# Modulated convolution module, feed-forward and attention layers over 512 tokens

A Trainium2 kernel in Tile, and a series of changes to it. Each change is traced through the code, then its result is given.

Most matrix products take their operands as a high and a low part and issue three matmuls per block into PSUM, through `mm3`. All PSUM tiles share one tag `ps` with eight buffers, and most SBUF tiles share one tag `g` with 48. Most modulation vectors come from generators in `b.bg`, which `tick` advances a step at a time between other work; once a chunk's products are summed, `mod_end` waits in `late` for `DELAY` ticks before it takes a `ps` tile. The convolution splits its 31 taps over diagonal matmuls, the scalar engine, Pool and the vector engine, and a LayerNorm on transposed PSUM tiles (`ln_stat`, `ln_norm`, `ln_put`) then feeds `down8`. Tile places the semaphores, and a slot is reused only after the last access to its earlier tile.

## The kernel

This version passes the check below. Parts that the changes do not touch are left out, as marked.

~~~python
from contextlib import ExitStack
import itertools
import math
import concourse.bass as bass
import concourse.tile as tile
from concourse import mybir
from concourse._compat import with_exitstack
F32 = mybir.dt.float32
F32R = mybir.dt.float32r
BF16 = mybir.dt.bfloat16
I32 = mybir.dt.int32
AF = mybir.ActivationFunctionType
ALU = mybir.AluOpType
AX = mybir.AxisListType
PSUM = bass.MemoryType.PSUM
DRAM = bass.MemoryType.DRAM
S = 512
D = 1024
NT = 4
DFF = 2816
NF = DFF // 128
CW = 31
EPS = 1e-6
NEG = -1e30
SENT = -3.0e38
THR = [0, 1, 2, 3, 4, 5, 6, 7, 8, 9, 10, 11, 12, 13, 14, 15,
       16, 19, 21, 24, 27, 31, 35, 40, 46, 52, 59, 67, 77, 87, 99, 113]
LINIT = 0.8 - 0.6 * math.exp(-0.3 * 1)
PE_TAPS = [7, 9, 3, 6, 21, 14, 18, 22]
POOL_TAPS = [1, 3, 6, 4, 4, 2, 3, 0]
ACT_TAPS = [0, 1, 5, 4, 4, 0, 3, 0]
START_PAIRS = 3
START_POOL = False
START_GROUPS = [(0, 1), (1, 1), (2, 2), (4, 2), (6, 2)]
DELAY = 12
CONV_MOD = (2, 3)
FFN_MOD = ()
FFN_RATE = 2
TICKS = [2, 3, 2, 2, 1, 1, 1, 1]
INS = ['x', 'mod_w', 'mod_b', 'norm_g', 'cm_b2', 'lam', 'rel_bias', 'positions_2', 'rel_bias_2', 'final_norm_g_2']
class Pair:
    def __init__(self, his, los):
        self.his, self.los = his, los
    def hi(self, k, a=0, b=S):
        return self.his[k // 2][:, k % 2, a:b]
    def lo(self, k, a=0, b=S):
        return self.los[k // 2][:, k % 2, a:b]
class Builder:
    def __init__(self, ctx, tc, t):
        self.tc, self.nc, self.t = tc, tc.nc, t
        E = ctx.enter_context
        self.gp = E(tc.tile_pool(name="g", bufs=48))
        self.cp = E(tc.tile_pool(name="c", bufs=1))
        self.smp = E(tc.tile_pool(name="sm", bufs=24))
        self.pp = E(tc.tile_pool(name="ps", bufs=8, space=PSUM))
        self.dp = E(tc.tile_pool(name="dr", bufs=1, space=DRAM))
        self.uid = 0
        self.pieces = {}
        self.specs, self.aux, _ = piece_list()
        self.n_dma = self.n_split = self.n_got = 0
        self.la, self.ld = 3, 5
        self.bg = []
        self.late = []
        self.delay = DELAY
        self.bgrate = 0
        self.hi_dve = 0
        self.lo_pool = False
        self.branch = False
    def nm(self, p):
        self.uid += 1
        return f"{p}{self.uid}"
    def G(self, shape, dt=F32, n="g"):
        return self.gp.tile(shape, dt, tag="g", name=self.nm(n))
    def C(self, shape, dt=F32, n="c"):
        return self.cp.tile(shape, dt, tag=self.nm("ct"), name=self.nm(n))
    def SM(self, w, dt=F32, n="sm"):
        return self.smp.tile([128, w], dt, tag="sm", name=self.nm(n))
    def PS(self, shape=None, n="ps", dt=F32):
        return self.pp.tile(shape or [128, 512], dt, tag="ps", name=self.nm(n))
    def wap(self, off, shape):
        k, n = shape[1], shape[2]
        return self.t['w_all'][off:off + 128 * k * n].rearrange("(p k n) -> p k n", p=128, k=k)
    def _dma(self):
        i = self.n_dma
        key, shape, off = self.specs[i]
        raw = self.G(shape, n="wr")
        self.nc.sync.dma_start(out=raw, in_=self.wap(off, shape))
        self.pieces[i] = raw
        self.n_dma += 1
    def _split(self):
        i = self.n_split
        while self.n_dma <= i:
            self._dma()
        raw = self.pieces[i]
        shape = self.specs[i][1]
        hi, lo = self.G(shape, F32R, n="wh"), self.G(shape, F32R, n="wl")
        if self.hi_dve and i % self.hi_dve == 0:
            self.nc.vector.tensor_copy(hi, raw)
        else:
            self.nc.scalar.copy(hi, raw)
        (self.nc.gpsimd if self.lo_pool else self.nc.vector).tensor_tensor(out=lo, in0=raw, in1=hi, op=ALU.subtract)
        self.pieces[i] = (hi, lo)
        self.n_split += 1
    def ahead(self, n=None):
        while self.n_split < min(self.n_got + (self.la if n is None else n), len(self.specs)):
            self._split()
        while self.n_dma < min(self.n_got + self.ld, len(self.specs)):
            self._dma()
    def get(self, key):
        i = self.n_got
        assert self.specs[i][0] == key, (self.specs[i][0], key)
        self.n_got += 1
        self.ahead()
        self.tick()
        return self.pieces.pop(i)
    def tick(self, n=None):
        for _ in range(self.bgrate if n is None else n):
            if self.late and self.late[0][1] <= 0:
                try:
                    next(self.late[0][2])
                except StopIteration:
                    self.late.pop(0)
            for e in self.late:
                e[1] -= 1
            while self.bg:
                try:
                    next(self.bg[0][1])
                    break
                except StopIteration:
                    self.bg.pop(0)
    def finish(self, tag):
        while any(b[0] == tag for b in self.bg):
            t, g = self.bg.pop(0)
            for _ in g:
                pass
        while any(e[0] == tag for e in self.late):
            for _ in self.late.pop(0)[2]:
                pass
    def col(self, name):
        a, n = COLS[name]
        return self.colt[:, a:a + n]
    def rstd(self, ss, n, w=1):
        sd = self.SM(w)
        self.nc.scalar.activation(out=sd, in_=ss, func=AF.Sqrt, scale=1.0 / n, bias=self.eps)
        r = self.SM(w)
        self.nc.vector.reciprocal(out=r, in_=sd)
        return r
    def mm3(self, ps, lh, ll, rh, rl, start, stop):
        mm = self.nc.tensor.matmul
        mm(ps, lh, rh, start=start, stop=False)
        mm(ps, lh, rl, start=False, stop=False)
        mm(ps, ll, rh, start=False, stop=stop)
    def up_mm(self, ps, w, h, a=0, b=S, nk=8, m=128):
        wh, wl = w
        for k in range(nk):
            self.mm3(ps[:m, a:b], wh[:, k, :m], wl[:, k, :m], h.hi(k, a, b), h.lo(k, a, b), k == 0, k == nk - 1)
    def newpair(self, nk, n="h"):
        return Pair([self.G([128, 2, S], F32R, n=n + "h") for _ in range((nk + 1) // 2)],
                    [self.G([128, 2, S], F32R, n=n + "l") for _ in range((nk + 1) // 2)])
    def mac_pool(self, acc, src, s, first=False, act=False):
        nc, n = self.nc, src.shape[-1]
        p = acc if first else self.G([128, n], n="mp")
        if act:
            nc.scalar.activation(out=p, in_=src, func=AF.Copy, scale=s)
        else:
            nc.gpsimd.tensor_tensor(out=p, in0=src, in1=s.to_broadcast([128, n]), op=ALU.mult)
        if not first:
            nc.gpsimd.tensor_tensor(out=acc, in0=acc, in1=p, op=ALU.add)
    def mod_chunk(self, l, j, kind, g=None, act=None):
        nc, t = self.nc, self.t
        acc = self.G([128, 1024], n="macc")
        raws = []
        def load(k):
            r = self.G([128, 1024], n="mraw")
            nc.sync.dma_start(out=r, in_=t['mod_w'][l, k * 128:(k + 1) * 128, j * 1024:(j + 1) * 1024])
            raws.append(r)
        if kind == 'bc':
            nc.gpsimd.memset(acc, 0.0)
            nc.sync.dma_start(out=acc[0:1, :], in_=t['mod_b'][l:l + 1, j * 1024:(j + 1) * 1024])
        load(0)
        yield
        for k in range(8):
            if k + 1 < 8:
                load(k + 1)
            yield
            first = not k and kind == 'col'
            self.mac_pool(acc, raws[k], self.cact[:, k:k + 1], first, k in (FFN_MOD if act is None else act))
            yield
        if kind == 'bc':
            gb = self.G([128, 1024], n="gbc")
            nc.sync.dma_start(out=gb, in_=g.partition_broadcast(128))
        self.late.append([f'm{l}{j}', self.delay, self.mod_end(l, j, kind, g, acc, gb if kind == 'bc' else None)])
    def mod_end(self, l, j, kind, g, acc, gb):
        nc = self.nc
        if kind == 'col':
            ps = self.PS([128, 8])
            for k in range(8):
                nc.tensor.matmul(ps[:, k:k + 1], acc[:, k * 128:(k + 1) * 128], self.ones[:, 0:1], start=True, stop=True)
            yield
            self.mod[l, j] = self.mod_fin(ps, l, j, g, 0, 8)
        else:
            for hf in range(2):
                ps = self.PS()
                nc.tensor.matmul(ps, self.ones, acc[:, hf * 512:hf * 512 + 512], start=True, stop=True)
                yield
                nc.vector.tensor_mul(gb[:, hf * 512:hf * 512 + 512], ps, gb[:, hf * 512:hf * 512 + 512])
            self.mod[l, j] = gb
        yield
    def mod_fin(self, ps, l, j, g, k0, n, o=None):
        nc = self.nc
        if o is None:
            o = self.C([128, 8], n="mcol")
        oo = o[:, k0:k0 + n]
        nc.vector.tensor_add(oo, ps, self.col(('mb', l, j))[:, k0:k0 + n])
        if g is not None:
            nc.vector.scalar_tensor_tensor(out=oo, in0=oo, scalar=1.0, in1=g[:, k0:k0 + n], op0=ALU.add, op1=ALU.mult)
        return o
    def sumsq(self, src, ss, n=1024):
        self.nc.scalar.activation(out=self.junk[:, :n], in_=src, func=AF.Square, accum_out=ss)
    def xr_of(self, tok, spill=True):
        nc = self.nc
        ss = self.SM(1)
        self.sumsq(self.x[tok], ss)
        r = self.rstd(ss, D)
# ... lines 225 to 231 left out
    def reload(self):
        for tok in range(NT):
            if self.x[tok] is None:
                self.x[tok] = self.G([128, D], n="x")
                self.nc.scalar.dma_start(out=self.x[tok], in_=self.xsrc[tok][tok * 128:tok * 128 + 128, :])
    def transp(self, src, nb=8):
        out = []
        for q in range((nb + 3) // 4):
# ... lines 240 to 245 left out
    def evac_mod(self, ps, tok, h, A, sh):
        nc = self.nc
        hf = self.G([128, 8, 128], n="hf")
        for k in range(8):
            nc.scalar.activation(out=hf[:, k, :], in_=ps[k // 4][:, k % 4, :], func=AF.Identity,
                                 scale=A[:, k:k + 1], bias=sh[:, k:k + 1])
        self.put(hf, tok, h)
    def put(self, hf, tok, h):
        nc = self.nc
        s = slice(tok * 128, tok * 128 + 128)
        for q in range(4):
            nc.vector.tensor_copy(h.his[q][:, :, s], hf[:, 2 * q:2 * q + 2, :])
            nc.vector.tensor_sub(h.los[q][:, :, s], hf[:, 2 * q:2 * q + 2, :], h.his[q][:, :, s])
    def evac_gain(self, ps, tok, h, g):
        hf = self.G([128, 8, 128], n="hf")
        for k in range(8):
            gk = g[:, k:k + 1] if g.shape[1] > 1 else g[:, 0:1]
            self.nc.scalar.activation(out=hf[:, k, :], in_=ps[k // 4][:, k % 4, :], func=AF.Copy, scale=gk)
        self.put(hf, tok, h)
    def post_norm(self, tok, y0, ps1, gb):
        nc = self.nc
        ss = self.SM(2)
# ... lines 268 to 276 left out
        nc.vector.tensor_add(self.x[tok], self.x[tok], tmp)
    def down(self, act, nk, key, half0, chain, T, E, tail=4, bias=None, early=False, tokens=None):
        nc = self.nc
        pk = list(range(0, nk, 2))
        def mm(ps, tok, w, k0, n):
            a, b = tok * 128, tok * 128 + 128
            for i in range(n):
                k = k0 + i
                self.mm3(ps, act.hi(k, a, b), act.lo(k, a, b), w[0][:, i, :], w[1][:, i, :],
                         k == 0 and bias is None, k == nk - 1)
        def begin(ps, half):
            if bias is not None:
                for i, bt in enumerate(bias):
                    nc.tensor.matmul(ps, self.ones1r, bt[:, half * 512:half * 512 + 512], start=i == 0, stop=False)
# ... lines 291 to 328 left out
        def part(tok, a, b):
            if not head and a == 0:
                begin(ps[tok], 1)
            for w, k0, n in ws[a:b]:
                mm(ps[tok], tok, w, k0, n)
# ... lines 334 to 347 left out
        chain(3, ps[3])
    def down8(self, act, key, chain, T, E, bias=None, pre=None):
        nc = self.nc
        la, self.la = self.la, 0
        rate, self.bgrate = self.bgrate, 0
        ws = [self.get((key, 0, k0)) for k0 in range(0, 8, 2)]
        self.bgrate = rate
        for tok in range(NT):
            if pre:
                while not pre(tok):
                    yield
            a, b = tok * 128, tok * 128 + 128
            ps = []
            for half in range(2):
                p = self.PS(n="acc")
                ps.append(p)
                if half and not tok:
                    ws += [self.get((key, 1, k0)) for k0 in range(0, 8, 2)]
                if bias is not None:
                    for i, bt in enumerate(bias):
                        nc.tensor.matmul(p, self.ones1r, bt[:, half * 512:half * 512 + 512], start=i == 0, stop=False)
                for k in range(8):
                    w = ws[half * 4 + k // 2]
                    self.mm3(p, act.hi(k, a, b), act.lo(k, a, b), w[0][:, k % 2, :], w[1][:, k % 2, :],
                             k == 0 and bias is None, k == 7)
                    if k == 5 and half == 1 and tok:
                        T(tok - 1)
                        E(tok - 1)
                    if k < 7:
                        yield
                self.tick(rate)
            if tok == NT - 1:
                self.la = la
                self.ahead()
            chain(tok, *ps)
            yield
    def start_units(self, units, h, T, E, nA=4, first=2):
        ps = []
        for i in range(nA):
            key, m, post = units[i]
            w = self.get(key)
            p = self.PS(n="up")
            ps.append((w, p, m, post))
            self.up_mm(p, w, h, 0, 256, m=m)
            if i == 0 and first == 2:
                T(2)
                E(2)
            if i == (2 if first == 2 else 1):
                T(3)
                E(3)
        for w, p, m, post in ps:
            self.up_mm(p, w, h, 256, 512, m=m)
            post(p)
        self.units(units[nA:], h)
    def units(self, units, h):
        for key, m, post in units:
            w = self.get(key)
            p = self.PS(n="up")
            self.up_mm(p, w, h, m=m)
            post(p)
GATE_ORDER = [8, 9, 10, 11, 12, 13, 14, 15, 0, 1, 2, 3, 4, 5, 6, 7]
def piece_list():
    P, lay, aux = [], [], {}
    off = [0]
    def add(key, shape, fn):
        P.append((key, shape, off[0]))
        lay.append(fn)
        off[0] += shape[0] * shape[1] * shape[2]
    def up(key, w, cols, nk=8):
        def fn(i):
            v = w(i).reshape(nk, 128, -1).transpose(1, 0, 2)
            return [v[:, :, c0:c0 + n] for c0, n in cols]
        add(key, [128, nk, sum(n for _, n in cols)], fn)
    def down(key, w, nk):
        for half in range(2):
            for k0 in range(0, nk, 2):
                n = min(2, nk - k0)
                add((key, half, k0), [128, n, 512], lambda i, k0=k0, n=n, half=half: [
                    w(i)[k0 * 128:(k0 + n) * 128, half * 512:half * 512 + 512].reshape(n, 128, 512).transpose(1, 0, 2)])
    W = START_PAIRS * 128
    for k in range(8):
        add(('w1k', k), [128, 1, 2 * W], lambda i, k=k: [
            i['cm_w1'][0, k * 128:k * 128 + 128, c0:c0 + W].reshape(128, 1, W) for c0 in (0, 1024)])
    for j in range(START_PAIRS, 8):
        up(('w1', 'a', j), lambda i: i['cm_w1'][0], [(j * 128, 128)])
        up(('w1', 'g', j), lambda i: i['cm_w1'][0], [(1024 + j * 128, 128)])
    down('w2', lambda i: i['cm_w2'][0], 8)
    def ffn(l):
        for j in range(NF):
            up(('fi', l, 'g', j), lambda i: i['ffn_w_in'][l], [(j * 128, 128)])
            up(('fi', l, 'v', j), lambda i: i['ffn_w_in'][l], [(DFF + j * 128, 128)])
        down(('fo', l), lambda i: i['ffn_w_out'][l], NF)
# ... lines 440 to 446 left out
    def wi(i):
        return i['w_in_2'][0]
# ... lines 449 to 455 left out
    def uq(i, a, e):
        return [i['w_uq_2'][0].reshape(2, 128, 8, 96)[:, :, :, a:e].transpose(1, 0, 2, 3).reshape(128, 2, 8 * (e - a))]
# ... lines 458 to 485 left out
COL_VECS = [('c', 8, lambda i: i['c'][0]), ('n00', 8, lambda i: i['norm_g'][0, 0]),
# ... lines 487 to 500 left out
COLS, NCOL = {}, 0
# ... lines 502 to 520 left out
def tile_model(ctx, tc, t, out, stop=None):
    b = Builder(ctx, tc, t)
    with tc.manual_schedule():
        try:
            program(b, t, out, stop)
        except Stop:
            pass
def program(b, t, out, stop):
    nc = b.nc
    ng = t['norm_g']
    def dump():
        b.reload()
        for tok in range(NT):
            nc.sync.dma_start(out=out[0, tok * 128:tok * 128 + 128, :], in_=b.x[tok])
        raise Stop
# ... lines 536 to 546 left out
    b.xd = b.dp.tile([S, D], F32, name="xd")
    b.mod = {}
    b.cact = b.C([128, 8], n="cact")
    nc.scalar.activation(out=b.cact, in_=b.col('c'), func=AF.Silu)
    h = b.newpair(8)
    A0, sh0 = b.C([128, 8], n="mcol"), b.C([128, 8], n="mcol")
    raws, accs, group = {}, {}, {}
    for k0, nk in START_GROUPS:
        for i in range(nk):
            group[k0 + i] = (k0, nk)
    def m_load(k0, nk):
        for c in (1, 0):
            for r in range(nk):
                off, shape = b.aux['m0', c, k0, r]
                raws[c, k0, r] = b.G(shape, n="mraw")
                nc.sync.dma_start(out=raws[c, k0, r], in_=b.wap(off, shape))
    def m_acc(k0, nk):
        ac = accs[k0] = b.G([128, 2, nk * 128], n="macc")
        for k in range(8):
            for c in (1, 0):
                w = raws[c, k0, k // (8 // nk)][:, k % (8 // nk), :]
                if not c and START_POOL:
                    b.mac_pool(ac[:, 0, :], w, b.cact[:, k:k + 1], not k)
                elif not k:
                    nc.vector.tensor_scalar(out=ac[:, c, :], in0=w, scalar1=b.cact[:, 0:1], scalar2=None, op0=ALU.mult)
                else:
                    nc.vector.scalar_tensor_tensor(out=ac[:, c, :], in0=w, scalar=b.cact[:, k:k + 1], in1=ac[:, c, :],
                                                   op0=ALU.mult, op1=ALU.add)
            yield
    def m_fin(k0, nk):
        ps = b.PS([128, 2, nk])
        for c in (1, 0):
            for i in range(nk):
                nc.tensor.matmul(ps[:, c, i:i + 1], accs[k0][:, c, i * 128:i * 128 + 128], b.ones[:, 0:1],
                                 start=True, stop=True)
        b.mod_fin(ps[:, 1, :], 0, 1, b.col('n00'), k0, nk, A0)
        b.mod_fin(ps[:, 0, :], 0, 0, None, k0, nk, sh0)
    def h_t(k):
        ps = b.PS([128, 4, 128])
        for tok in range(NT):
            nc.tensor.transpose(ps[:, tok, :], xrs[tok][:, k * 128:k * 128 + 128], b.ident)
        return ps
    def h_evac(k, ps):
        p = ps.rearrange("p a c -> p (a c)")
        hf = b.G([128, 512], n="hf")
        nc.scalar.activation(out=h.hi(k), in_=p, func=AF.Identity, scale=A0[:, k:k + 1], bias=sh0[:, k:k + 1])
        nc.scalar.activation(out=hf, in_=p, func=AF.Identity, scale=A0[:, k:k + 1], bias=sh0[:, k:k + 1])
        nc.vector.tensor_sub(h.lo(k), hf, h.hi(k))
    cb1, cdwb, lng, lnb = b.col('b1'), b.col('dwb'), b.col('lng'), b.col('lnb')
    taps = b.col('taps')
    taph, tapl = b.C([128, 8 * CW], F32R, n="taph"), b.C([128, 8 * CW], F32R, n="tapl")
    dg = {}
    def diags(js):
        for j in js:
            dg[j] = []
            for k in range(PE_TAPS[j]):
                if k % 8 == 0:
                    dg[j].append((b.G([128, 8, 128], F32R, n="dh"), b.G([128, 8, 128], F32R, n="dl")))
                for tt, d in zip((taph, tapl), dg[j][k // 8]):
                    nc.scalar.activation(out=d[:, k % 8, :], in_=b.ident, func=AF.Copy,
                                         scale=tt[:, k * 8 + j:k * 8 + j + 1].bitcast(F32))
                if k % 2:
                    yield
            yield
    b.la, b.ld, b.lo_pool = 0, 0, True
    m_load(*START_GROUPS[0])
    b.x = [b.G([128, D], n="x") for i in range(NT)]
    b.xsrc = {}
    for tok in range(NT):
        nc.sync.dma_start(out=b.x[tok], in_=t['x'][0, tok * 128:tok * 128 + 128, :])
    for _ in m_acc(*START_GROUPS[0]):
        pass
    xrs = [b.xr_of(tok, spill=False) for tok in range(NT)]
    b._dma()
    m_load(*START_GROUPS[1])
    b._dma()
    m_load(*START_GROUPS[2])
    b._dma()
    nc.sync.dma_start(out=b.colt[:, NCOL0:], in_=t['cols'][:, NCOL0:])
    b.ahead(1)
    ex = diags([0, 1, 2, 3])
    m_fin(*START_GROUPS[0])
    h_evac(0, h_t(0))
    gemv = itertools.chain(*[m_acc(*g) for g in START_GROUPS[1:]])
    def steps(n):
        for _ in range(n):
            next(gemv, None)
    steps(8)
    b.ahead(2)
    acc = [b.PS(n="up") for _ in range(2 * START_PAIRS)]
    b.bg = [(k, b.mod_chunk(*a, act=CONV_MOD)) for k, a in [
        ('m02', (0, 2, 'bc', ng[0, 1])), ('m04', (0, 4, 'col', b.col('n02'))), ('m03', (0, 3, 'col'))]]
    for k in range(8):
        if k < 5:
            b._dma()
        else:
            b.ld = 5
        if k in (0, 2):
            m_load(*START_GROUPS[3 + k // 2])
        steps(2 if k else 3)
        wh, wl = b.get(('w1k', k))
        n = len(acc)
        def mms(i0, i1):
            for i in range(i0, i1):
                b.mm3(acc[i], wh[:, 0, i * 128:i * 128 + 128], wl[:, 0, i * 128:i * 128 + 128], h.hi(k), h.lo(k),
                      k == 0, k == 7)
        mms(0, n // 2)
# ... lines 654 to 658 left out
        steps(2 if k else 3)
        b.ahead(2)
        if k == 0:
            nc.vector.tensor_copy(taph, taps)
            nc.vector.tensor_sub(tapl, taps, taph)
        else:
            next(ex, None)
            next(ex, None)
        mms(n // 2, n)
        if k >= 5:
            b.tick(TICKS[k])
    b.la, b.ld, b.lo_pool = 3, 5, False
    b2 = []
    brow = b.G([1, 1024], n="b2")
    nc.sync.dma_start(out=brow, in_=t['cm_b2'][0:1])
    for i in range(2):
        b2.append(b.G([1, 1024], F32R, n="b2s"))
    nc.vector.tensor_copy(b2[0], brow)
    nc.vector.tensor_sub(b2[1], brow, b2[0])
    z = [b.G([128, 2, S], n="z") for _ in range(4)]
    u, zp, pz = {}, {}, {}
    def glu(j, pa, pg):
        sg = b.G([128, 512], n="sg")
        nc.scalar.activation(out=sg, in_=pg, func=AF.Sigmoid, bias=cb1[:, 8 + j:9 + j])
        uf, uh, ul = b.G([128, CW - 1 + S], n="u"), b.G([128, CW - 1 + S], F32R, n="uh"), b.G([128, CW - 1 + S], F32R, n="ul")
        nc.vector.memset(uf[:, 0:CW - 1], 0.0)
        nc.vector.scalar_tensor_tensor(out=uf[:, CW - 1:], in0=pa, scalar=cb1[:, j:j + 1], in1=sg,
                                       op0=ALU.add, op1=ALU.mult)
        nc.scalar.copy(uh, uf)
        nc.vector.tensor_sub(ul, uf, uh)
        u[j] = (uf, uh, ul)
    def conv_pe(j):
        n = PE_TAPS[j]
        uf, uh, ul = u[j]
        zp[j] = b.PS(n="zp")
        for k in range(n):
            dh, dl = dg[j][k // 8]
            b.mm3(zp[j], dh[:, k % 8, :], dl[:, k % 8, :], uh[:, k:k + S], ul[:, k:k + S], k == 0, k == n - 1)
        dg.pop(j)
        k = CW - 1
        pz[j] = b.G([128, 512], n="pz")
        nc.scalar.activation(out=pz[j], in_=uf[:, k:k + S], func=AF.Identity, scale=taps[:, k * 8 + j:k * 8 + j + 1],
                             bias=cdwb[:, j:j + 1])
        k = CW - 2 - POOL_TAPS[j]
        nc.scalar.activation(out=z[j // 2][:, j % 2, :], in_=uf[:, k:k + S], func=AF.Copy, scale=taps[:, k * 8 + j:k * 8 + j + 1])
        for k in range(CW - 1 - POOL_TAPS[j], CW - 1):
            b.mac_pool(pz[j], uf[:, k:k + S], taps[:, k * 8 + j:k * 8 + j + 1], act=k >= CW - 1 - ACT_TAPS[j])
    def conv_dve(j):
        uf = u[j][0]
        zz = z[j // 2][:, j % 2, :]
        pend = [zz, zp[j]]
        ks = list(range(PE_TAPS[j], CW - 2 - POOL_TAPS[j]))
        for i, k in enumerate(ks):
            a = pend[i % 2]
            nc.vector.scalar_tensor_tensor(out=a, in0=uf[:, k:k + S], scalar=taps[:, k * 8 + j:k * 8 + j + 1], in1=a,
                                           op0=ALU.mult, op1=ALU.add)
        nc.vector.tensor_add(zz, zz, zp.pop(j))
        nc.vector.tensor_add(zz, zz, pz.pop(j))
        u.pop(j)
    dgen = diags([4, 5, 6, 7])
    rb = rel_biases(b, t)
    glu(0, acc[0], acc[START_PAIRS])
    for j in range(8):
        b.tick(TICKS[0])
        next(rb, None)
        if START_PAIRS + j < 8:
            q = START_PAIRS + j
            pa, pg = b.PS(n="up"), b.PS(n="up")
            b.up_mm(pa, b.get(('w1', 'a', q)), h)
            if j == 0:
                for i in range(1, START_PAIRS):
                    glu(i, acc[i], acc[START_PAIRS + i])
                del acc
                for _ in ex:
                    pass
                conv_pe(0)
            b.up_mm(pg, b.get(('w1', 'g', q)), h)
        next(rb, None)
        for _ in range(6):
            next(dgen, None)
        b.tick(TICKS[1])
        if j < 7:
            conv_pe(j + 1)
        conv_dve(j)
        b.tick(TICKS[2])
        if START_PAIRS + j < 8:
            glu(q, pa, pg)
    b.lo_pool = True
    b.ahead(4)
    b.lo_pool = False
    b.branch = True
    for _ in rb:
        pass
    a_ = b.newpair(8)
    mv = b.C([128, NT, 2], n="mv")
    lsd, lrs = b.SM(4), b.SM(4)
    pst, zn = {}, {}
    def ln_stat(tok):
        s = slice(tok * 128, tok * 128 + 128)
        pst[tok] = []
        st = b.SM(12)
        for q in range(2):
            p = b.PS([128, 4, 128])
            for i in range(4):
                k = 4 * q + i
                nc.tensor.transpose(p[:, i, :], z[k // 2][:, k % 2, s], b.ident)
            pst[tok].append(p)
            nc.vector.bn_stats(out=st[:, q * 6:q * 6 + 6], in_=p.rearrange("p a c -> p (a c)"))
        nc.vector.bn_aggr(out=mv[:, tok, :], in_=st.rearrange("p (a c) -> p a c", c=6))
        nc.scalar.activation(out=lsd[:, tok:tok + 1], in_=mv[:, tok, 1:2], func=AF.Sqrt, bias=b.eps)
        b.tick(TICKS[3])
    def ln_norm(tok):
        nc.vector.reciprocal(out=lrs[:, tok:tok + 1], in_=lsd[:, tok:tok + 1])
        zn[tok] = b.G([128, 1024], n="zn")
        for q in range(2):
            nc.vector.tensor_scalar(out=zn[tok][:, q * 512:q * 512 + 512], in0=pst[tok][q].rearrange("p a c -> p (a c)"),
                                    scalar1=mv[:, tok, 0:1], scalar2=lrs[:, tok:tok + 1], op0=ALU.subtract, op1=ALU.mult)
        pst.pop(tok)
    def ln_put(tok):
        pb = b.transp(zn.pop(tok))
        hf = b.G([128, 8, 128], n="hf")
        for k in range(8):
            nc.scalar.activation(out=hf[:, k, :], in_=pb[k // 4][:, k % 4, :], func=AF.Silu,
                                 scale=lng[:, k:k + 1], bias=lnb[:, k:k + 1])
        b.put(hf, tok, a_)
    def ln_tok(tok):
        if tok == 0:
            ln_stat(0)
            ln_stat(1)
            ln_norm(0)
            ln_norm(1)
            ln_put(0)
            ln_stat(2)
            ln_stat(3)
            ln_put(1)
            ln_norm(2)
            ln_norm(3)
        elif tok == 1:
            ln_put(2)
        elif tok == 2:
            ln_put(3)
        return True
    if stop == 'conf_in':
        dump()
    sk1, bias2 = b.rb
    y0 = {}
    def half0(tok, ps):
        if tok % 2 == 0:
            y0[-1] = b.G([128, 2, 512], n="y0")
        y0[tok] = y0[-1][:, tok % 2, :]
        nc.scalar.copy(y0[tok], ps)
    xr, tp = {}, {}
    def mk_chain(gb):
        def chain(tok, ps):
            b.post_norm(tok, y0.pop(tok), ps, gb())
            xr[tok] = b.xr_of(tok)
        return chain
    def chain8(gb):
        def chain(tok, ps0, ps1):
            b.post_norm(tok, ps0, ps1, gb())
            xr[tok] = b.xr_of(tok)
        return chain
    def T(tok):
        tp[tok] = b.transp(xr.pop(tok))
    def T_keep(tok):
        tp[tok] = b.transp(xr[tok])
    def ffn(l, fin):
# ... lines 826 to 838 left out
        def post_g(j):
            def f(ps):
                o = conv3(ps, j)
                nc.scalar.activation(out=o, in_=o, func=AF.Silu)
                pend[j] = o
            return f
        def post_v(j):
            def f(ps):
                o = conv3(ps, NF + j)
                g = pend.pop(j)
                nc.vector.tensor_mul(o, o, g)
                if j % 2 == 0:
                    inter.his.append(b.G([128, 2, S], F32R, n="ih"))
                    inter.los.append(b.G([128, 2, S], F32R, n="il"))
                nc.scalar.copy(inter.hi(j), o)
                nc.vector.tensor_sub(inter.lo(j), o, inter.hi(j))
            return f
        units = []
        for j in range(NF):
            units.append((('fi', l, 'g', j), 128, post_g(j)))
            units.append((('fi', l, 'v', j), 128, post_v(j)))
        return units, inter
    def run_ffn(l, E, h, bg, rate, chain, T2, E2):
        units, inter = ffn(l, None)
        b.bg += bg
        b.bgrate = rate
        b.start_units(units, h, T, E, first=3)
        b.down(inter, NF, ('fo', l), half0, chain, T2, E2)
    b.bgrate = FFN_RATE
    h = b.newpair(8)
    def E_mod(h, l, ja, js):
        def E(tok):
            if tok == 0:
                b.finish(f'm{l}{ja}')
                b.finish(f'm{l}{js}')
            b.evac_mod(tp.pop(tok), tok, h, b.mod[l, ja], b.mod[l, js])
        return E
    E = E_mod(h, 0, 4, 3)
    b.reload()
    for i, _ in enumerate(b.down8(a_, 'w2', chain8(lambda: b.finish('m02') or b.mod[0, 2]), T, E, bias=b2, pre=ln_tok)):
        if i % TICKS[4] == 0:
            b.tick(1)
    if stop == 'conf':
        dump()
    def lam_gen():
        lamt = b.G([128, 256], n="lamt")
        nc.sync.dma_start(out=lamt, in_=t['lam'][0].rearrange("a d -> (a d)").partition_broadcast(128))
        yield
        yield
        lp = b.SM(2)
        junk = b.G([128, 64], n="junk")
        for i in range(2):
            nc.vector.tensor_mul(junk, lamt[:, 128 * i:128 * i + 64], lamt[:, 128 * i + 64:128 * i + 128])
            nc.vector.reduce_sum(lp[:, i:i + 1], junk, axis=AX.X)
        le = b.SM(2)
        nc.scalar.activation(out=le, in_=lp, func=AF.Exp)
        b.nlam = nlam = b.C([128, 1], n="nlam")
        nc.vector.scalar_tensor_tensor(out=nlam, in0=le[:, 0:1], scalar=-1.0, in1=le[:, 1:2], op0=ALU.mult, op1=ALU.add)
        nc.vector.tensor_scalar(out=nlam, in0=nlam, scalar1=-LINIT, scalar2=None, op0=ALU.add)
        yield
    mods = [('lam', lam_gen()), ('m05', b.mod_chunk(0, 5, 'bc', ng[0, 3])), ('m12', b.mod_chunk(1, 2, 'bc', ng[1, 1])),
            ('m11', b.mod_chunk(1, 1, 'col', b.col('n10'))), ('m10', b.mod_chunk(1, 0, 'col')),
            ('m14', b.mod_chunk(1, 4, 'col', b.col('n12'))), ('m13', b.mod_chunk(1, 3, 'col')),
            ('m15', b.mod_chunk(1, 5, 'bc', ng[1, 3]))]
    holder = {}
    def E_kv(tok):
        if tok == 0:
            holder['kv'] = b.newpair(8)
        b.evac_gain(tp.pop(tok), tok, holder['kv'], b.col('kvg'))
    run_ffn(0, E, h, mods, FFN_RATE, mk_chain(lambda: b.mod[0, 5]), T_keep, E_kv)
    if stop == 'ffn0':
        dump()
    nlam = b.nlam
    b.finish('m15')
    hkv, hq = holder['kv'], b.newpair(8)
    E_q = E_mod(hq, 1, 1, 0)
    v = [b.G([128, 1024], n="v") for _ in range(NT)]
    for half in range(2):
        la, b.la = b.la, 0
        ws = [b.get(('wv', half, k0)) for k0 in range(0, 8, 2)]
        b.la = la
        for tok in range(NT):
            p = b.PS(n="v")
            a, e = tok * 128, tok * 128 + 128
# ... lines 923 to 926 left out
            if half == 0:
                if tok < 2:
                    T_keep(2 + tok)
                    E_kv(2 + tok)
                b.ahead(tok + 1)
            else:
# ... lines 933 to 998 left out
    def attn1_t(hd, qb, pt):
        p = b.PS([128, 4, 128], n="aT")
        for kb in range(qb + 1):
            nc.tensor.transpose(p[:, kb, :], pt[:, 0, kb * 128:kb * 128 + 128], b.ident)
        at = b.G([128, 4, 128], n="at")
        nc.scalar.copy(at[:, :qb + 1, :], p[:, :qb + 1, :])
        return at
    def attn1_v(hd, qb, at, ri):
        p = b.PS([128, 128], n="pv")
        for kb in range(qb + 1):
            nc.tensor.matmul(p, at[:, kb, :], v[kb][:, hd * 128:hd * 128 + 128], start=kb == 0, stop=kb == qb)
        oo = o[qb][:, hd * 128:hd * 128 + 128]
        nc.scalar.activation(out=oo, in_=p, func=AF.Copy, scale=ri[:, 0:1])
        nc.scalar.activation(out=b.junk[:, 0:128], in_=p, func=AF.Square, scale=ri[:, 0:1], accum_out=oss[qb][:, hd:hd + 1])
# ... lines 1013 to 1036 left out
    E = E_mod(h, 1, 4, 3)
# ... lines 1038 to 1062 left out
    def fill(i, part):
        n = (112 * (2 * i + part + 1)) // 52 - (112 * (2 * i + part)) // 52 if i < 26 else 4
        for _ in range(n):
            advance()
# ... lines 1067 to 1072 left out
    def E_b2(tok):
        if tok == 0:
            holder['h2'] = b.newpair(8)
        b.evac_gain(tp.pop(tok), tok, holder['h2'], ang2)
# ... lines 1077 to 1080 left out
def second(b, t, out, stop, T, tp, xr, holder, E_b2, bias2, pipeline, bgt, qlg, kvl, mlg, dump, half0):
# ... lines 1082 to 1087 left out
    SWAP = [(j + 16) % 32 for j in range(32)]
    def G2(n):
        g = b.G([128, 2, 512], n=n)
        return [g[:, 0, :], g[:, 1, :]]
# ... lines 1092 to 1097 left out
    def p_ikak(ps):
        nc.scalar.copy(ikt[0:64, :], ps[0:64, :])
        nc.vector.tensor_copy(ikt[64:128, :], ps[0:64, :])
        nc.scalar.copy(akt[0:64, :], ps[64:128, :])
        nc.vector.tensor_copy(akt[64:128, :], ps[64:128, :])
    def p_mix(ps):
        nc.scalar.copy(mix[0:100, :], ps[0:100, :])
        sw = b.G([128, 512], n="sw")
        nc.vector.stream_shuffle(sw[64:96, :], mix[64:96, :], SWAP)
        nc.vector.tensor_mul(krope[64:96, :], mix[64:96, :], cos_t[64:96, :])
        nc.vector.tensor_mul(sw[64:96, :], sw[64:96, :], sin_t[64:96, :])
        nc.vector.tensor_add(krope[64:96, :], krope[64:96, :], sw[64:96, :])
    def cp(dst, scale=1.0):
        def f(ps):
            nc.scalar.activation(out=dst, in_=ps, func=AF.Copy, scale=scale)
        return f
# ... lines 1114 to 1118 left out
    def latent(src, g, n, dst):
# ... lines 1120 to 1126 left out
        R = b.G([128, 512], n="R")
# ... lines 1128 to 1179 left out
    def qr_up():
        wh, wl = b.get('uqr')
        for j in range(2):
# ... lines 1183 to 1194 left out
            yield
    def unit_gen(key, act, post, nk=8):
        w = b.get(key)
        p = b.PS(n="unit")
# ... lines 1199 to 1204 left out
    def alternate(x, y, n):
        for _ in x:
            for _ in range(n):
                next(y, None)
        for _ in y:
            pass
# ... lines 1211 to 1251 left out
    SCB = 96 ** -0.5
# ... lines 1253 to 1297 left out
    def att_t(hd, qb, pt2):
        p = b.PS([128, 4, 128], n="aT")
        for kb in range(qb + 1):
            nc.tensor.transpose(p[:, kb, :], pt2[:, 0, kb * 128:kb * 128 + 128], b.ident)
        at = pt2[:, 1, :].rearrange("p (a c) -> p a c", c=128)
        nc.vector.tensor_copy(at[:, :qb + 1, :], p[:, :qb + 1, :])
        return at
    def mk_v(val, od):
        def f(hd, qb, at, ri):
            p = b.PS([128, 64], n="pv")
            for kb in range(qb + 1):
                nc.tensor.matmul(p, at[:, kb, :], val(kb, hd), start=kb == 0, stop=kb == qb)
            nc.scalar.activation(out=od[qb][:, hd * 64:hd * 64 + 64], in_=p, func=AF.Copy, scale=ri)
        return f
    hb = b.C([128, 16], n="hb")
    nc.vector.tensor_scalar(out=hb, in0=bgt, scalar1=0.5, scalar2=None, op0=ALU.mult)
    def gate(j):
        def f(ps):
            if j % 2 == 0:
                gates[j // 2] = b.G([128, 2, 512], n="gate")
            nc.scalar.activation(out=gates[j // 2][:, j % 2, :], in_=ps, func=AF.Tanh, scale=0.5, bias=hb[:, j:j + 1])
        return f
    def branch_b(j):
        def f(ps):
            g = gates[4 + j // 2][:, j % 2, :]
            nc.vector.scalar_tensor_tensor(out=g, in0=g, scalar=1.0, in1=ps, op0=ALU.add, op1=ALU.mult)
        return f
# ... lines 1325 to 1329 left out
    age = {}
    def cmaj(tok, src, dst):
        ps = b.transp(src[tok], 4)[0]
        a = slice(tok * 128, tok * 128 + 128)
# ... lines 1334 to 1338 left out
    def advance():
# ... lines 1340 to 1343 left out
        while fillers:
# ... lines 1345 to 1347 left out
            except StopIteration:
                fillers.pop(0)
    def s_of(kind, hd, qb):
        if kind == 'd' and not oa:
            oa.extend(G2("oa") + G2("oa"))
# ... lines 1353 to 1355 left out
        return (mla_s if kind == 'm' else dsa_s)(hd, qb)
    def v_of(kind, hd, qb, at, ri):
        vals[kind](hd, qb, at, ri)
    def done(j):
        kind, hd, qb = todo[j]
        if hd == 7:
            if kind == 'd' and not ya:
                ya.append(b.newpair(4, n="ya"))
            age[kind, qb] = 0
    plan = [3.4] * 32 + [1.6] * 40
    owed = [0.0]
    def fill(i, part):
        owed[0] += plan[i] / 2
        while owed[0] >= 1:
            owed[0] -= 1
            advance()
        b.tick(1)
# ... lines 1373 to 1385 left out
    def half_add(tok, ps):
        nc.vector.tensor_add(b.x[tok][:, 0:512], b.x[tok][:, 0:512], ps)
    def chain3(tok, ps0, ps1):
        half_add(tok, ps0)
        nc.vector.tensor_add(b.x[tok][:, 512:], b.x[tok][:, 512:], ps1)
        xr[tok] = b.xr_of(tok)
    def E3(tok):
        if tok == 0:
            holder['h3'] = b.newpair(8)
        b.evac_gain(tp.pop(tok), tok, holder['h3'], mlg)
# ... lines 1396 to 1416 left out
    def none(*a):
        pass
    def add1(tok, ps):
        nc.vector.tensor_add(b.x[tok][:, 512:], b.x[tok][:, 512:], ps)
# ... lines 1421 to 1434 left out
def rope_tables(b, t):
# ... lines 1436 to 1447 left out
    MAGIC = 12582912.0
# ... lines 1449 to 1471 left out
def rel_biases(b, t):
# ... lines 1473 to 1502 left out
    fd1 = b.dp.tile([8, 384], F32, name="fd1")
    nc.sync.dma_start(out=fd1, in_=f1)
    yield
    sk1 = b.dp.tile([8, 128, 384], F32, name="sk1")
# ... lines 1507 to 1515 left out
    fd2 = b.dp.tile([8, 1024], F32, name="fd2")
    nc.sync.dma_start(out=fd2, in_=f2)
    yield
    sk2 = b.dp.tile([8, 128, 640], F32, name="sk2")
    nc.sync.dma_start(out=sk2, in_=fd2[:, 0:640].unsqueeze(1).to_broadcast([8, 128, 640]))
    yield
    bias2 = b.dp.tile([8, S, S], F32, name="bias2")
# ... lines 1523 to 1576 left out
def build(nc, arrays, stop=None):
    t = {}
    for name, a in arrays.items():
        t[name] = nc.dram_tensor(f"in_{name}_dram", a.shape, mybir.dt.from_np(a.dtype), kind="ExternalInput").ap()
    out = nc.dram_tensor("out_0_dram", (1, 512, 1024), F32, kind="ExternalOutput").ap()
    with tile.TileContext(nc) as tc:
        tile_model(tc, t, out, stop)
# ... lines 1584 to 1593 left out
~~~

## The check

Each version is built for the chip and then run in the instruction-level simulator with its race detector on. The run must end, and the outputs must be finite and agree with the reference within bounds. A version can fail by a data race (a PSUM bank conflict among them), a semaphore race, a deadlock, NaN or inf, wrong values, a read of memory that it has not written, or a refusal by the build. The simulator fills memory that was never written with NaN and refuses most reads of bytes that still belong to an earlier tile. Tile gives a tile its slot at its first write; tiles of one tag take their slots in the order in which the code first writes them, while other ready work may be reordered; a deadlock over slots is found when the kernel is built.

## Change 1, to the kernel above

~~~diff
--- before.py
+++ after.py
@@ -26,17 +26,15 @@
 THR = [0, 1, 2, 3, 4, 5, 6, 7, 8, 9, 10, 11, 12, 13, 14, 15,
        16, 19, 21, 24, 27, 31, 35, 40, 46, 52, 59, 67, 77, 87, 99, 113]
 LINIT = 0.8 - 0.6 * math.exp(-0.3 * 1)
-PE_TAPS = [7, 9, 3, 6, 21, 14, 18, 22]
-POOL_TAPS = [1, 3, 6, 4, 4, 2, 3, 0]
-ACT_TAPS = [0, 1, 5, 4, 4, 0, 3, 0]
+PE_TAPS = [7, 3, 3, 7, 11, 19, 19, 22]
+POOL_TAPS = [2, 3, 3, 1, 5, 0, 2, 2]
 START_PAIRS = 3
 START_POOL = False
 START_GROUPS = [(0, 1), (1, 1), (2, 2), (4, 2), (6, 2)]
-DELAY = 12
-CONV_MOD = (2, 3)
+DELAY = 18
+CONV_MOD = (2, 3, 5, 7)
 FFN_MOD = ()
 FFN_RATE = 2
-TICKS = [2, 3, 2, 2, 1, 1, 1, 1]
 INS = ['x', 'mod_w', 'mod_b', 'norm_g', 'cm_b2', 'lam', 'rel_bias', 'positions_2', 'rel_bias_2', 'final_norm_g_2']
 class Pair:
     def __init__(self, his, los):
@@ -157,13 +155,10 @@
     def newpair(self, nk, n="h"):
         return Pair([self.G([128, 2, S], F32R, n=n + "h") for _ in range((nk + 1) // 2)],
                     [self.G([128, 2, S], F32R, n=n + "l") for _ in range((nk + 1) // 2)])
-    def mac_pool(self, acc, src, s, first=False, act=False):
+    def mac_pool(self, acc, src, s, first=False):
         nc, n = self.nc, src.shape[-1]
         p = acc if first else self.G([128, n], n="mp")
-        if act:
-            nc.scalar.activation(out=p, in_=src, func=AF.Copy, scale=s)
-        else:
-            nc.gpsimd.tensor_tensor(out=p, in0=src, in1=s.to_broadcast([128, n]), op=ALU.mult)
+        nc.gpsimd.tensor_tensor(out=p, in0=src, in1=s.to_broadcast([128, n]), op=ALU.mult)
         if not first:
             nc.gpsimd.tensor_tensor(out=acc, in0=acc, in1=p, op=ALU.add)
     def mod_chunk(self, l, j, kind, g=None, act=None):
@@ -184,7 +179,13 @@
                 load(k + 1)
             yield
             first = not k and kind == 'col'
-            self.mac_pool(acc, raws[k], self.cact[:, k:k + 1], first, k in (FFN_MOD if act is None else act))
+            if k in (FFN_MOD if act is None else act):
+                p = acc if first else self.G([128, 1024], n="mp")
+                nc.scalar.activation(out=p, in_=raws[k], func=AF.Copy, scale=self.cact[:, k:k + 1])
+                if not first:
+                    nc.gpsimd.tensor_tensor(out=acc, in0=acc, in1=p, op=ALU.add)
+            else:
+                self.mac_pool(acc, raws[k], self.cact[:, k:k + 1], first)
             yield
         if kind == 'bc':
             gb = self.G([128, 1024], n="gbc")
@@ -634,8 +635,6 @@
     steps(8)
     b.ahead(2)
     acc = [b.PS(n="up") for _ in range(2 * START_PAIRS)]
-    b.bg = [(k, b.mod_chunk(*a, act=CONV_MOD)) for k, a in [
-        ('m02', (0, 2, 'bc', ng[0, 1])), ('m04', (0, 4, 'col', b.col('n02'))), ('m03', (0, 3, 'col'))]]
     for k in range(8):
         if k < 5:
             b._dma()
@@ -665,8 +664,6 @@
             next(ex, None)
             next(ex, None)
         mms(n // 2, n)
-        if k >= 5:
-            b.tick(TICKS[k])
     b.la, b.ld, b.lo_pool = 3, 5, False
     b2 = []
     brow = b.G([1, 1024], n="b2")
@@ -702,7 +699,7 @@
         k = CW - 2 - POOL_TAPS[j]
         nc.scalar.activation(out=z[j // 2][:, j % 2, :], in_=uf[:, k:k + S], func=AF.Copy, scale=taps[:, k * 8 + j:k * 8 + j + 1])
         for k in range(CW - 1 - POOL_TAPS[j], CW - 1):
-            b.mac_pool(pz[j], uf[:, k:k + S], taps[:, k * 8 + j:k * 8 + j + 1], act=k >= CW - 1 - ACT_TAPS[j])
+            b.mac_pool(pz[j], uf[:, k:k + S], taps[:, k * 8 + j:k * 8 + j + 1])
     def conv_dve(j):
         uf = u[j][0]
         zz = z[j // 2][:, j % 2, :]
@@ -717,9 +714,11 @@
         u.pop(j)
     dgen = diags([4, 5, 6, 7])
     rb = rel_biases(b, t)
+    b.bg = [(k, b.mod_chunk(*a, act=CONV_MOD)) for k, a in [
+        ('m02', (0, 2, 'bc', ng[0, 1])), ('m04', (0, 4, 'col', b.col('n02'))), ('m03', (0, 3, 'col'))]]
     glu(0, acc[0], acc[START_PAIRS])
     for j in range(8):
-        b.tick(TICKS[0])
+        b.tick(3)
         next(rb, None)
         if START_PAIRS + j < 8:
             q = START_PAIRS + j
@@ -736,11 +735,11 @@
         next(rb, None)
         for _ in range(6):
             next(dgen, None)
-        b.tick(TICKS[1])
+        b.tick(3)
         if j < 7:
             conv_pe(j + 1)
         conv_dve(j)
-        b.tick(TICKS[2])
+        b.tick(3)
         if START_PAIRS + j < 8:
             glu(q, pa, pg)
     b.lo_pool = True
@@ -751,9 +750,9 @@
         pass
     a_ = b.newpair(8)
     mv = b.C([128, NT, 2], n="mv")
-    lsd, lrs = b.SM(4), b.SM(4)
-    pst, zn = {}, {}
-    def ln_stat(tok):
+    lsd, lrs, lnbias = b.SM(4), b.SM(4), b.SM(4)
+    pst = {}
+    for tok in range(NT):
         s = slice(tok * 128, tok * 128 + 128)
         pst[tok] = []
         st = b.SM(12)
@@ -766,9 +765,9 @@
             nc.vector.bn_stats(out=st[:, q * 6:q * 6 + 6], in_=p.rearrange("p a c -> p (a c)"))
         nc.vector.bn_aggr(out=mv[:, tok, :], in_=st.rearrange("p (a c) -> p a c", c=6))
         nc.scalar.activation(out=lsd[:, tok:tok + 1], in_=mv[:, tok, 1:2], func=AF.Sqrt, bias=b.eps)
-        b.tick(TICKS[3])
+    nc.vector.reciprocal(out=lrs, in_=lsd)
+    zn = {}
     def ln_norm(tok):
-        nc.vector.reciprocal(out=lrs[:, tok:tok + 1], in_=lsd[:, tok:tok + 1])
         zn[tok] = b.G([128, 1024], n="zn")
         for q in range(2):
             nc.vector.tensor_scalar(out=zn[tok][:, q * 512:q * 512 + 512], in0=pst[tok][q].rearrange("p a c -> p (a c)"),
@@ -783,20 +782,14 @@
         b.put(hf, tok, a_)
     def ln_tok(tok):
         if tok == 0:
-            ln_stat(0)
-            ln_stat(1)
             ln_norm(0)
             ln_norm(1)
             ln_put(0)
-            ln_stat(2)
-            ln_stat(3)
+            ln_norm(2)
             ln_put(1)
-            ln_norm(2)
             ln_norm(3)
-        elif tok == 1:
-            ln_put(2)
-        elif tok == 2:
-            ln_put(3)
+        elif tok < 3:
+            ln_put(tok + 1)
         return True
     if stop == 'conf_in':
         dump()
@@ -864,6 +857,7 @@
         b.bgrate = rate
         b.start_units(units, h, T, E, first=3)
         b.down(inter, NF, ('fo', l), half0, chain, T2, E2)
+    b.finish('m02')
     b.bgrate = FFN_RATE
     h = b.newpair(8)
     def E_mod(h, l, ja, js):
@@ -875,9 +869,8 @@
         return E
     E = E_mod(h, 0, 4, 3)
     b.reload()
-    for i, _ in enumerate(b.down8(a_, 'w2', chain8(lambda: b.finish('m02') or b.mod[0, 2]), T, E, bias=b2, pre=ln_tok)):
-        if i % TICKS[4] == 0:
-            b.tick(1)
+    for _ in b.down8(a_, 'w2', chain8(lambda: b.mod[0, 2]), T, E, bias=b2, pre=ln_tok):
+        pass
     if stop == 'conf':
         dump()
     def lam_gen():
~~~

The change retunes the convolution tap split, drops `ACT_TAPS` and `TICKS`, starts the modulation chunks later, takes all four tokens' LayerNorm statistics before `down8`, and finishes `m02` ahead of it. Two things are to be checked: whether no `mod_end` tile needs a `ps` buffer while `pst` holds all eight, and whether each `dg[j]` is complete when `conv_pe(j)` reads it.

Three `b.tick(3)` calls in each of eight convolution steps make 72 ticks. A chunk yields 17 times, so `m02` enters `late` at tick 18, `m04` at 35 and `m03` at 52. A delay of 18 puts the first matmuls of their `mod_end` at ticks 37, 54 and 71. The `tensor_mul` calls of `m02` run at ticks 38 and 39, and `mod_fin` runs at 55 for `m04` and at 72 for `m03`. The statistics loop contains no tick, and the entry left in `late` has only its closing `yield` to leave. So the eight tiles of `pst` have the pool to themselves until `ln_norm` frees them.

`for _ in ex` exhausts `dg[0]` to `dg[3]` before `conv_pe(0)`. For n taps `diags` yields `n // 2 + 1` times, so 11, 19 and 19 taps complete `dg[4]`, `dg[5]` and `dg[6]` after 6, 16 and 26 steps of `dgen`, and the 22nd tap of `dg[7]` is written at step 37. Six steps per `j` give 24, 30, 36 and 42 before `conv_pe(4)` to `conv_pe(7)`, so every read finds its diagonals.

Verdict: it passes the check.

Result: the version passed the check.

## Change 2, to the kernel above

~~~diff
--- before.py
+++ after.py
@@ -26,17 +26,16 @@
 THR = [0, 1, 2, 3, 4, 5, 6, 7, 8, 9, 10, 11, 12, 13, 14, 15,
        16, 19, 21, 24, 27, 31, 35, 40, 46, 52, 59, 67, 77, 87, 99, 113]
 LINIT = 0.8 - 0.6 * math.exp(-0.3 * 1)
-PE_TAPS = [7, 9, 3, 6, 21, 14, 18, 22]
-POOL_TAPS = [1, 3, 6, 4, 4, 2, 3, 0]
-ACT_TAPS = [0, 1, 5, 4, 4, 0, 3, 0]
+PE_TAPS = [7, 3, 3, 7, 11, 19, 19, 22]
+POOL_TAPS = [2, 3, 3, 1, 5, 0, 2, 2]
 START_PAIRS = 3
 START_POOL = False
 START_GROUPS = [(0, 1), (1, 1), (2, 2), (4, 2), (6, 2)]
-DELAY = 12
-CONV_MOD = (2, 3)
+DELAY = 18
+CONV_MOD = (2, 3, 5, 7)
 FFN_MOD = ()
 FFN_RATE = 2
-TICKS = [2, 3, 2, 2, 1, 1, 1, 1]
+TICKS = [2, 2, 2, 2, 3]
 INS = ['x', 'mod_w', 'mod_b', 'norm_g', 'cm_b2', 'lam', 'rel_bias', 'positions_2', 'rel_bias_2', 'final_norm_g_2']
 class Pair:
     def __init__(self, his, los):
@@ -157,13 +156,10 @@
     def newpair(self, nk, n="h"):
         return Pair([self.G([128, 2, S], F32R, n=n + "h") for _ in range((nk + 1) // 2)],
                     [self.G([128, 2, S], F32R, n=n + "l") for _ in range((nk + 1) // 2)])
-    def mac_pool(self, acc, src, s, first=False, act=False):
+    def mac_pool(self, acc, src, s, first=False):
         nc, n = self.nc, src.shape[-1]
         p = acc if first else self.G([128, n], n="mp")
-        if act:
-            nc.scalar.activation(out=p, in_=src, func=AF.Copy, scale=s)
-        else:
-            nc.gpsimd.tensor_tensor(out=p, in0=src, in1=s.to_broadcast([128, n]), op=ALU.mult)
+        nc.gpsimd.tensor_tensor(out=p, in0=src, in1=s.to_broadcast([128, n]), op=ALU.mult)
         if not first:
             nc.gpsimd.tensor_tensor(out=acc, in0=acc, in1=p, op=ALU.add)
     def mod_chunk(self, l, j, kind, g=None, act=None):
@@ -184,7 +180,13 @@
                 load(k + 1)
             yield
             first = not k and kind == 'col'
-            self.mac_pool(acc, raws[k], self.cact[:, k:k + 1], first, k in (FFN_MOD if act is None else act))
+            if k in (FFN_MOD if act is None else act):
+                p = acc if first else self.G([128, 1024], n="mp")
+                nc.scalar.activation(out=p, in_=raws[k], func=AF.Copy, scale=self.cact[:, k:k + 1])
+                if not first:
+                    nc.gpsimd.tensor_tensor(out=acc, in0=acc, in1=p, op=ALU.add)
+            else:
+                self.mac_pool(acc, raws[k], self.cact[:, k:k + 1], first)
             yield
         if kind == 'bc':
             gb = self.G([128, 1024], n="gbc")
@@ -634,8 +636,6 @@
     steps(8)
     b.ahead(2)
     acc = [b.PS(n="up") for _ in range(2 * START_PAIRS)]
-    b.bg = [(k, b.mod_chunk(*a, act=CONV_MOD)) for k, a in [
-        ('m02', (0, 2, 'bc', ng[0, 1])), ('m04', (0, 4, 'col', b.col('n02'))), ('m03', (0, 3, 'col'))]]
     for k in range(8):
         if k < 5:
             b._dma()
@@ -665,8 +665,6 @@
             next(ex, None)
             next(ex, None)
         mms(n // 2, n)
-        if k >= 5:
-            b.tick(TICKS[k])
     b.la, b.ld, b.lo_pool = 3, 5, False
     b2 = []
     brow = b.G([1, 1024], n="b2")
@@ -702,7 +700,7 @@
         k = CW - 2 - POOL_TAPS[j]
         nc.scalar.activation(out=z[j // 2][:, j % 2, :], in_=uf[:, k:k + S], func=AF.Copy, scale=taps[:, k * 8 + j:k * 8 + j + 1])
         for k in range(CW - 1 - POOL_TAPS[j], CW - 1):
-            b.mac_pool(pz[j], uf[:, k:k + S], taps[:, k * 8 + j:k * 8 + j + 1], act=k >= CW - 1 - ACT_TAPS[j])
+            b.mac_pool(pz[j], uf[:, k:k + S], taps[:, k * 8 + j:k * 8 + j + 1])
     def conv_dve(j):
         uf = u[j][0]
         zz = z[j // 2][:, j % 2, :]
@@ -717,6 +715,8 @@
         u.pop(j)
     dgen = diags([4, 5, 6, 7])
     rb = rel_biases(b, t)
+    b.bg = [(k, b.mod_chunk(*a, act=CONV_MOD)) for k, a in [
+        ('m02', (0, 2, 'bc', ng[0, 1])), ('m04', (0, 4, 'col', b.col('n02'))), ('m03', (0, 3, 'col'))]]
     glu(0, acc[0], acc[START_PAIRS])
     for j in range(8):
         b.tick(TICKS[0])
@@ -791,9 +791,9 @@
             ln_stat(2)
             ln_stat(3)
             ln_put(1)
+        elif tok == 1:
             ln_norm(2)
             ln_norm(3)
-        elif tok == 1:
             ln_put(2)
         elif tok == 2:
             ln_put(3)
~~~

The change retunes the tap split and `TICKS`, drops `ACT_TAPS`, starts the modulation chunks just before the convolution loop, and moves `ln_norm(2)` and `ln_norm(3)` to the call for token 1. Two things are to be checked: whether `down8` and `mod_end` find `ps` buffers while `pst[2]` and `pst[3]` stay held, and whether PE, Pool, scalar and vector taps cover all `CW` taps once.

Six ticks per convolution step make 48, and each `ln_stat` adds two. `m02` uses PSUM at ticks 37 to 39, inside the loop. `m04` takes its tile at tick 54, ending `ln_stat(2)`, after `ln_norm(0)` and `ln_norm(1)` freed four; `pst[2]`, that tile and `pst[3]` make five, and tick 55 runs its `mod_fin`. In token 0 of `down8`, `pst[2]`, `pst[3]` and two accumulators hold six. The caller gives ticks 57 to 59, `self.tick(rate)` 60 and 61, four `get` calls 62 to 69, and the caller 70 and 71. Tick 71 opens the tile of `m03`, the seventh, and `mod_fin` frees it at tick 72. `ln_tok(1)` then frees `pst[2]` and `pst[3]`, so eight buffers suffice.

PE takes taps 0 to `PE_TAPS[j] - 1`, vector `PE_TAPS[j]` to `28 - POOL_TAPS[j]`, scalar `29 - POOL_TAPS[j]` and 30, and Pool those between the two scalar taps. For `j` = 4 that is 0–10, 11–23, 24 and 30, 25–29. `PE_TAPS[j]` never exceeds `29 - POOL_TAPS[j]`, so each tap occurs once.

Verdict: it passes the check.

Result: the version passed the check.

## Change 3, on top of change 2

~~~diff
--- before.py
+++ after.py
@@ -764,11 +764,12 @@
                 nc.tensor.transpose(p[:, i, :], z[k // 2][:, k % 2, s], b.ident)
             pst[tok].append(p)
             nc.vector.bn_stats(out=st[:, q * 6:q * 6 + 6], in_=p.rearrange("p a c -> p (a c)"))
+        b.tick(TICKS[3])
         nc.vector.bn_aggr(out=mv[:, tok, :], in_=st.rearrange("p (a c) -> p a c", c=6))
         nc.scalar.activation(out=lsd[:, tok:tok + 1], in_=mv[:, tok, 1:2], func=AF.Sqrt, bias=b.eps)
-        b.tick(TICKS[3])
+    nc.vector.reciprocal(out=lrs, in_=lsd)
+    zn = {}
     def ln_norm(tok):
-        nc.vector.reciprocal(out=lrs[:, tok:tok + 1], in_=lsd[:, tok:tok + 1])
         zn[tok] = b.G([128, 1024], n="zn")
         for q in range(2):
             nc.vector.tensor_scalar(out=zn[tok][:, q * 512:q * 512 + 512], in0=pst[tok][q].rearrange("p a c -> p (a c)"),
~~~

The change moves the tick in `ln_stat` ahead of `bn_aggr` and replaces the per-token reciprocal in `ln_norm` with one reciprocal over all of `lsd`, placed after the definition of `ln_stat`. Two things are to be checked: whether a `mod_end` tile started by the moved tick can get and release its `ps` buffer, and whether all of `lsd` is written before that reciprocal reads it.

The loop still gives 48 ticks and each `ln_stat` two, so tick 54 falls in `ln_stat(2)`, now ahead of `bn_aggr`. There `m04` takes a `ps` tile. `ln_norm(0)` and `ln_norm(1)` have been emitted by then, so only `pst[2]` stands beside it, and the pair of `pst[3]` makes five of eight. Tick 55, in `ln_stat(3)`, runs `mod_fin` and releases it. This place holds.

`lsd` comes from `b.SM(4)`, and its only writer is `nc.scalar.activation(out=lsd[:, tok:tok + 1], ...)` inside `ln_stat`. `ln_stat` is only defined at this point; its calls are in `ln_tok`, which `down8` reaches through `pre`, further down in `program`. `nc.vector.reciprocal(out=lrs, in_=lsd)` stands at the level of `program` itself, directly after that definition, so it is emitted with none of the four columns written.

The vector engine therefore reads a tile that nothing has filled. A chip would be harmed too: `lrs` is not computed again after `lsd` is written, so `ln_norm` would scale by the reciprocal of whatever the slot held.

Verdict: it reads memory that it has not written, or goes out of bounds.

Result: the version read memory that it had not written, or went out of bounds.

~~~text
RuntimeError: Attempt to read data for sbuf tensor sm368_3250 (id: 314) accessed memory that's uninitialized
~~~

## Change 4, on top of change 1

~~~diff
--- before.py
+++ after.py
@@ -35,6 +35,7 @@
 CONV_MOD = (2, 3, 5, 7)
 FFN_MOD = ()
 FFN_RATE = 2
+TICKS = [2, 2, 2, 2, 3]
 INS = ['x', 'mod_w', 'mod_b', 'norm_g', 'cm_b2', 'lam', 'rel_bias', 'positions_2', 'rel_bias_2', 'final_norm_g_2']
 class Pair:
     def __init__(self, his, los):
@@ -718,7 +719,7 @@
         ('m02', (0, 2, 'bc', ng[0, 1])), ('m04', (0, 4, 'col', b.col('n02'))), ('m03', (0, 3, 'col'))]]
     glu(0, acc[0], acc[START_PAIRS])
     for j in range(8):
-        b.tick(3)
+        b.tick(TICKS[0])
         next(rb, None)
         if START_PAIRS + j < 8:
             q = START_PAIRS + j
@@ -735,11 +736,11 @@
         next(rb, None)
         for _ in range(6):
             next(dgen, None)
-        b.tick(3)
+        b.tick(TICKS[1])
         if j < 7:
             conv_pe(j + 1)
         conv_dve(j)
-        b.tick(3)
+        b.tick(TICKS[2])
         if START_PAIRS + j < 8:
             glu(q, pa, pg)
     b.lo_pool = True
@@ -763,6 +764,7 @@
                 nc.tensor.transpose(p[:, i, :], z[k // 2][:, k % 2, s], b.ident)
             pst[tok].append(p)
             nc.vector.bn_stats(out=st[:, q * 6:q * 6 + 6], in_=p.rearrange("p a c -> p (a c)"))
+        b.tick(TICKS[3])
         nc.vector.bn_aggr(out=mv[:, tok, :], in_=st.rearrange("p (a c) -> p a c", c=6))
         nc.scalar.activation(out=lsd[:, tok:tok + 1], in_=mv[:, tok, 1:2], func=AF.Sqrt, bias=b.eps)
     nc.vector.reciprocal(out=lrs, in_=lsd)
@@ -857,7 +859,6 @@
         b.bgrate = rate
         b.start_units(units, h, T, E, first=3)
         b.down(inter, NF, ('fo', l), half0, chain, T2, E2)
-    b.finish('m02')
     b.bgrate = FFN_RATE
     h = b.newpair(8)
     def E_mod(h, l, ja, js):
@@ -869,8 +870,9 @@
         return E
     E = E_mod(h, 0, 4, 3)
     b.reload()
-    for _ in b.down8(a_, 'w2', chain8(lambda: b.mod[0, 2]), T, E, bias=b2, pre=ln_tok):
-        pass
+    for i, _ in enumerate(b.down8(a_, 'w2', chain8(lambda: b.finish('m02') or b.mod[0, 2]), T, E, bias=b2, pre=ln_tok)):
+        if i % TICKS[4] == 0:
+            b.tick(1)
     if stop == 'conf':
         dump()
     def lam_gen():
~~~

The change lowers the ticks per convolution step, adds ticks inside the LayerNorm statistics loop and during `down8`, and moves `finish('m02')` into the chain callback. Two things are to be checked: whether `b.mod[0, 2]` is set before `post_norm` reads it, and whether any `mod_end` tile begun in the statistics loop frees its `ps` buffer without waiting on a later `pst` tile.

Six ticks in each of eight steps make 48. `m02` enters `late` at tick 18, so its `mod_end` steps come at ticks 37, 38 and 39, in step `j` = 6, and the third sets `b.mod[0, 2]`. The chain callback reads it in `down8`, after that. This place holds.

The statistics loop ticks twice per token, after both transposed tiles of that token. Ticks 53 and 54 belong to token 2. `m04` entered `late` at tick 35, so tick 54 writes its `ps` tile. Held are then six tiles of `pst[0]` to `pst[2]` and this one, seven. Token 3's first tile takes the eighth slot, and its second finds none.

The tile of `m04` is freed by `mod_fin`, a vector add emitted at tick 55, behind the `bn_stats` of the very tile that waits; `tc.manual_schedule()` makes each engine issue its instructions in the order written. The other seven wait for `ln_norm`, which needs `nc.vector.reciprocal(out=lrs, in_=lsd)`, hence token 3's statistics. Transpose waits for slot, `bn_stats` for transpose, every release for `bn_stats`: the circle is closed.

Verdict: it deadlocks.

Result: the version deadlocked.

~~~text
DeadlockException: Deadlock detected!
Tile ps385_3320 (needed by I-3321, InstMatmult from kernel.py::764) is waiting for a slot of tag 'ps' of pool 'ps' (bufs=8); all of that tag's slots are held by ps372_3254, ps373_3260, ps376_3272, ps377_3278, ps380_3290, ps381_3296, ps382_3302, ps384_3314.
If the tiles on a line above must be live at the same time, raise bufs= for their tag or give some of them another tag.
  line 1585, in kernel: build(nc, arrays)
  line 1577, in build: with tile.TileContext(nc) as tc:
~~~

## Change 5, on top of change 1

~~~diff
--- before.py
+++ after.py
@@ -27,7 +27,7 @@
        16, 19, 21, 24, 27, 31, 35, 40, 46, 52, 59, 67, 77, 87, 99, 113]
 LINIT = 0.8 - 0.6 * math.exp(-0.3 * 1)
 PE_TAPS = [7, 3, 3, 7, 11, 19, 19, 22]
-POOL_TAPS = [2, 3, 3, 1, 5, 0, 2, 2]
+POOL_TAPS = [3, 4, 4, 2, 6, 2, 3, 3]
 START_PAIRS = 3
 START_POOL = False
 START_GROUPS = [(0, 1), (1, 1), (2, 2), (4, 2), (6, 2)]
@@ -35,6 +35,7 @@
 CONV_MOD = (2, 3, 5, 7)
 FFN_MOD = ()
 FFN_RATE = 2
+PM = (1, 0)
 INS = ['x', 'mod_w', 'mod_b', 'norm_g', 'cm_b2', 'lam', 'rel_bias', 'positions_2', 'rel_bias_2', 'final_norm_g_2']
 class Pair:
     def __init__(self, his, los):
@@ -191,6 +192,20 @@
             gb = self.G([128, 1024], n="gbc")
             nc.sync.dma_start(out=gb, in_=g.partition_broadcast(128))
         self.late.append([f'm{l}{j}', self.delay, self.mod_end(l, j, kind, g, acc, gb if kind == 'bc' else None)])
+    def mod_pe(self, l, j, g=None):
+        nc = self.nc
+        raws = []
+        for k in range(8):
+            raws.append(self.G([128, 1024], n="mraw"))
+            nc.sync.dma_start(out=raws[k], in_=self.t['mod_w'][l, k * 128:(k + 1) * 128, j * 1024:(j + 1) * 1024])
+        yield
+        ps = self.PS([128, 8])
+        for i in range(8):
+            for k in range(8):
+                nc.tensor.matmul(ps[:, i:i + 1], raws[k][:, i * 128:i * 128 + 128], self.cact[:, k:k + 1],
+                                 start=k == 0, stop=k == 7)
+            yield
+        self.mod[l, j] = self.mod_fin(ps, l, j, g, 0, 8)
     def mod_end(self, l, j, kind, g, acc, gb):
         nc = self.nc
         if kind == 'col':
@@ -715,7 +730,7 @@
     dgen = diags([4, 5, 6, 7])
     rb = rel_biases(b, t)
     b.bg = [(k, b.mod_chunk(*a, act=CONV_MOD)) for k, a in [
-        ('m02', (0, 2, 'bc', ng[0, 1])), ('m04', (0, 4, 'col', b.col('n02'))), ('m03', (0, 3, 'col'))]]
+        ('m02', (0, 2, 'bc', ng[0, 1])), ('m04', (0, 4, 'col', b.col('n02')))]]
     glu(0, acc[0], acc[START_PAIRS])
     for j in range(8):
         b.tick(3)
@@ -748,6 +763,11 @@
     b.branch = True
     for _ in rb:
         pass
+    pm = b.mod_pe(0, 3)
+    def pmod(n):
+        for _ in range(n):
+            next(pm, None)
+    pmod(1 + PM[0])
     a_ = b.newpair(8)
     mv = b.C([128, NT, 2], n="mv")
     lsd, lrs, lnbias = b.SM(4), b.SM(4), b.SM(4)
@@ -762,6 +782,7 @@
                 k = 4 * q + i
                 nc.tensor.transpose(p[:, i, :], z[k // 2][:, k % 2, s], b.ident)
             pst[tok].append(p)
+            pmod(PM[1])
             nc.vector.bn_stats(out=st[:, q * 6:q * 6 + 6], in_=p.rearrange("p a c -> p (a c)"))
         nc.vector.bn_aggr(out=mv[:, tok, :], in_=st.rearrange("p (a c) -> p a c", c=6))
         nc.scalar.activation(out=lsd[:, tok:tok + 1], in_=mv[:, tok, 1:2], func=AF.Sqrt, bias=b.eps)
@@ -784,6 +805,7 @@
         if tok == 0:
             ln_norm(0)
             ln_norm(1)
+            pmod(9)
             ln_put(0)
             ln_norm(2)
             ln_put(1)
~~~

The change raises `POOL_TAPS` and computes modulation chunk (0, 3) by accumulating matmuls in a new generator `mod_pe`, stepped around the LayerNorm code instead of through `b.bg`. Two things are to be checked: whether the `pmod` calls carry `mod_pe` through `mod_fin` before `E(0)` reads `b.mod[0, 3]`, and whether its eight `raws` and its `ps` tile get slots beside the live `g` tiles and `pst`.

`mod_pe` yields once after its loads and once per column, and its tenth step runs `mod_fin`. `pmod(1 + PM[0])` gives two steps, `pmod(PM[1])` gives none with `PM = (1, 0)`, and `pmod(9)` in `ln_tok(0)` gives the rest. `E(0)` is called in token 1 of `down8`, so in code order `b.mod[0, 3]` is set first.

The eight `raws` stand in `g` beside four `z` tiles, eight parts from `b.ahead(4)` and a few others, well under 48. The second step writes column 0 of the `ps` tile before the statistics loop, and only `mod_fin` reads that tile. The loop then takes two tiles per token and frees none: 1 + 6 after token 2, and the first tile of token 3 is the eighth. Its second tile is a ninth.

That transpose waits for a slot. The `pst` tiles wait for `ln_norm`, which needs `reciprocal(out=lrs, in_=lsd)` over four columns, and column 3 needs `bn_stats` of the missing tile. The modulation tile waits for `pmod(9)`, emitted behind `ln_norm(0)` and `ln_norm(1)`, with its vector add queued after theirs. No slot can come free.

Verdict: it deadlocks.

Result: the version deadlocked.

~~~text
DeadlockException: Deadlock detected!
Tile ps389_3327 (needed by I-3328, InstMatmult from kernel.py::783) is waiting for a slot of tag 'ps' of pool 'ps' (bufs=8); all of that tag's slots are held by ps364_3254, ps379_3276, ps380_3282, ps382_3291, ps383_3297, ps385_3306, ps386_3312, ps388_3321.
If the tiles on a line above must be live at the same time, raise bufs= for their tag or give some of them another tag.
  line 1605, in kernel: build(nc, arrays)
  line 1597, in build: with tile.TileContext(nc) as tc:
~~~
